# A change to a kernel

A Trainium2 kernel in raw Bass. Each change is traced through the code before it is run; then its result is given, and at the end why.

## The inputs

From the reference program:

~~~python
D_MODEL = 1024
BATCH = 1
SEQ = 512
DEPTH = 2
DEC_BATCH = 8
DEC_SEQ = 1
PAST_LEN = 2048
PAGE_SIZE = 128
MIX_WIDTH = D_MODEL
HEAD_DIM = 64
NSA_WIDTH = MIX_WIDTH // 2
NSA_HEADS = NSA_WIDTH // HEAD_DIM
NSA_KV_HEADS = 2
HEADS_PER_KV = NSA_HEADS // NSA_KV_HEADS
KV_WIDTH = NSA_KV_HEADS * HEAD_DIM
N_BRANCH = 3
CMP_STRIDE = 16
CMP_BLOCK = 2 * CMP_STRIDE
CMP_HIDDEN = HEAD_DIM
SEL_BLOCK = 64
SEL_TOPN = 16
WINDOW = 512
ROPE_THETA = 500000.0
ROPE_DIM = HEAD_DIM // 4
Q_BLOCK = 64
RWKV_WIDTH = MIX_WIDTH - NSA_WIDTH
RWKV_HEAD = 64
RWKV_HEADS = RWKV_WIDTH // RWKV_HEAD
DECAY_LORA = 64
AAA_LORA = 64
GATE_LORA = 128
NSA_PROJ = NSA_WIDTH + 6 * KV_WIDTH + N_BRANCH * NSA_HEADS
RWKV_PROJ = 3 * RWKV_WIDTH + DECAY_LORA + AAA_LORA + GATE_LORA
IN_PROJ = NSA_PROJ + RWKV_PROJ
D_FF = 2816
CONV_WIDTH = 3
NORM_EPS = 1e-6
LNX_EPS = 64e-5
NEG = -1e30
FORCED_SCORE = 1e9
kernel_name = "hybrid_nsa_rwkv7_convffn_step"
~~~

The reference program's inputs, by name, type and shape:

~~~text
x_prompt: float32 [1, 512, 1024]
x_sample: float32 [8, 1, 1024]
cache_kv: float32 [2, 160, 128, 4, 2, 64]
page_table: int32 [8, 16]
state_win: float32 [2, 8, 512, 2, 2, 64]
state_wkv: float32 [2, 8, 8, 64, 64]
state_shift: float32 [2, 8, 1792]
state_conv: float32 [2, 8, 2, 2816]
norm_mix_pre: float32 [2, 1024]
norm_mix_post: float32 [2, 1024]
norm_ffn_pre: float32 [2, 1024]
norm_ffn_post: float32 [2, 1024]
w_in: float32 [2, 1024, 3096]
w_out: float32 [2, 1024, 1024]
cmp_pe: float32 [2, 2, 32, 64]
cmp_w1: float32 [2, 2, 32, 64, 64]
cmp_w2: float32 [2, 2, 64, 64]
rwkv_mu: float32 [2, 1792]
rwkv_w0: float32 [2, 512]
rwkv_w_up: float32 [2, 64, 512]
rwkv_a0: float32 [2, 512]
rwkv_a_up: float32 [2, 64, 512]
rwkv_g_up: float32 [2, 128, 512]
rwkv_k_k: float32 [2, 512]
rwkv_k_a: float32 [2, 512]
rwkv_r_k: float32 [2, 8, 64]
rwkv_lnx_w: float32 [2, 512]
rwkv_lnx_b: float32 [2, 512]
ffn_w_up: float32 [2, 1024, 5632]
ffn_conv_w: float32 [2, 3, 2816]
ffn_conv_b: float32 [2, 2816]
ffn_w_down: float32 [2, 2816, 1024]
~~~

## The kernel

This version passes the check below. Parts that the changes do not touch are left out, as marked.

~~~python
from contextlib import ExitStack
import math
import numpy as np
import concourse.bass as bass
from concourse import mybir
F32 = mybir.dt.float32
F32R = mybir.dt.float32r
I32 = mybir.dt.int32
ALU = mybir.AluOpType
ACT = mybir.ActivationFunctionType
AX = mybir.AxisListType.X
P = 128
D_MODEL, SEQ, DEPTH, DEC, PAST, PAGE = 1024, 512, 2, 8, 2048, 128
HD, HEADS, GROUPS = 64, 8, 2
PER = HEADS // GROUPS
TOK = SEQ + DEC
HALF = TOK // 2
TQ = TOK // 4
KB = D_MODEL // P
PAGES = PAST // PAGE
# ... lines 21 to 23 left out
NCS = (PAST + 1) // STRIDE - 1
# ... lines 25 to 29 left out
RJ = RW // P
RP = 3 * RJ + 2
FF = 2816
FT = FF // P
NT = 10
CH = 64
SC = 128
NQ = SEQ // P
NEG = -1e30
ROWS = DEC * HEADS
QR = 32
LAST_SC = SEQ // SC - 1
QD = DEC // 2
USLOT = 3
ACT_PAGES = 4
EPS, LNX_EPS = 1e-6, 64e-5
C_IN, N_IN = 0, NT + 1 + RP
C_OUT = N_IN
C_UP = C_OUT + KB
C_DOWN = C_UP + 2 * FT
DCH = [(0, 8), (8, 16), (16, FT)]
N_CHUNK = C_DOWN + 3 * KB
# ... lines 52 to 56 left out
NG = FT - PAIRS
# ... lines 58 to 145 left out
MIXED = list(range(RJ, 2 * RJ)) + list(range(RJ))
# ... lines 147 to 150 left out
UNITS = [(t, i, brs) for t in range(NQ) for i in range(PER) for brs in (((0, 1),) if t < NQ // 2 else ((0,), (1,)))]
# ... lines 152 to 158 left out
    for sc in range(SEQ // SC):
# ... lines 160 to 250 left out
        first, last = FIRST[t], FIRST[t + 1] - 1
# ... lines 252 to 326 left out
    for key, _, _, after in smp:
# ... lines 328 to 335 left out
    for key, _, _, after in smp:
# ... lines 337 to 351 left out
def merged_order():
    smp, att = sample_thread(), att_thread()
    rows = (step_thread(), *rwkv_threads(), early_thread(), page_thread(smp), att, smp, load_thread(smp), warm_thread(att))
    at, order = [0] * len(rows), []
# ... lines 356 to 360 left out
            order.append(key)
    return order
def count(names):
    return {n: i + 1 for i, n in enumerate(names.split())}
MM_AT = count("c_scores c_same c_imp win_max_t win_max_b win_den win_turn win_out0 win_out1 "
              "sel_new sel_max_t sel_max_b sel_den sel_turn0 sel_turn1 sel_own sel_out0 sel_out1")
V_AT = count("c_max c_weigh c_impt c_top win_max win_max_r win_nm win_rr win_pt win_add0 win_add1 "
             "sel_bias0 sel_bias1 sel_max sel_max_r sel_nm sel_rr sel_pt0 sel_pt1 sel_own_add sel_add0 sel_add1")
A_AT = count("c_exp win_exp win_vo0 win_vo1 sel_exp sel_vo0 sel_vo1")
U_WK, U_WV = 2 * DEC, 2 * DEC + 2
U_SK, U_SV = U_WV + 2, U_WV + 2 + DEC
# ... lines 372 to 377 stand in the diff
        self.eng, self.sem, self.n = eng, sem, 0
    def go(self, ins):
        self.n += 1
        ins.then_inc(self.sem, 1)
    def settle(self):
        self.eng.wait_ge(self.sem, self.n)
    def do(self, ins):
        self.go(ins)
        self.settle()
    def tell(self, sem):
        self.settle()
        self.eng.sem_inc(sem, 1)
def build(nc, I, O):
    with ExitStack() as ctx:
        def sb(name, shape, dt=F32):
            return ctx.enter_context(nc.sbuf_tensor(name, shape, dt))
# ... lines 394 to 397 left out
        hm = sb("hm", [P, KB, TOK])
# ... lines 399 to 420 left out
        arena = sb("arena", [P, ARENA])
# ... lines 422 to 428 left out
        SKIP = 2 * NG
        def passed(n):
            return n if n < C_UP + 2 * PAIRS else n - SKIP
# ... lines 432 to 435 left out
        def w_high(l, n):
# ... lines 437 to 442 left out
        def w_low(l, n):
# ... lines 444 to 465 left out
        HS, HS_IN = 20480, 8432
# ... lines 467 to 472 left out
        gg = at(RJ, SC)
# ... lines 474 to 476 left out
        rk = at(RJ, SC)
# ... lines 478 to 493 left out
        last = at(RP, 1 + DEC)
# ... lines 495 to 533 left out
        osum = at(ROWS)
# ... lines 535 to 544 left out
        own = more(ROWS)
# ... lines 546 to 577 left out
        sq2 = at(KB, TOK)
# ... lines 579 to 581 left out
        hm_hi = at_bytes("hm_hi", arena_base, HS, [P, KB, TOK])
        hm_lo = at_bytes("hm_lo", arena_base, HS + KB * TOK, [P, KB, TOK])
# ... lines 584 to 648 left out
        ps = ctx.enter_context(nc.psum_tensor("ps", [P, 8, 512], F32))
# ... lines 650 to 660 left out
        S = {n: ctx.enter_context(nc.semaphore(n)) for n in names}
        T = {n: ctx.enter_context(nc.semaphore("rwkv_" + n)) for n in PER_SC}
        c_ready = [ctx.enter_context(nc.semaphore(f"c_ready{i}")) for i in range(USLOT)]
        SL = [{**S, **counted, **layered[l]} for l in range(DEPTH)]
# ... lines 665 to 672 left out
        block = ctx.enter_context(nc.Block())
# ... lines 674 to 676 left out
        def columns(l):
            def C(name, i=None):
                lo, hi = COLS[name]
                return par[:, l, lo:hi] if i is None else par[:, l, lo + i:lo + i + 1]
# ... lines 681 to 687 left out
        def halves(a):
            return a.rearrange("p (h n) -> p h n", h=2)
        def b4(i, n=SC):
            return ps[:, i, 0:RJ * n].rearrange("p (j n) -> p j n", j=RJ)
        wide_read = ps[:, 0:2, :].rearrange("p a (n w) -> p (a n) w", w=WIDE)
        spread = [ps[:, 6 + q // 2, q % 2 * TQ:(q % 2 + 1) * TQ] for q in range(4)]
        STORES, LOADS, SPLITS = 16 * (3 + DEC), 32, 3 * KB + FT
# ... lines 695 to 701 left out
        def landed(eng, l, g, pair):
            place, sems = (val_place, val_in) if pair == "V" else (lambda n: n % 2, gate_in)
            same = [n for n in range(NG) if place(n) == place(g)]
            eng.wait_ge(sems[place(g)], 16 * (l * len(same) + same.index(g) + 2))
        def pair_free(eng, S, l, g, pair, first=3):
            back = 3 if pair == "V" else 2
            if g >= back:
                eng.wait_ge(S["q_pe"], SEVENS * l + SEVEN_AT[g - back, LAST[pair]])
            else:
                eng.wait_ge(S["w_used"], C_UP + first)
        def ring_free(eng, S, l, n):
            if C_DOWN <= n < C_DOWN + RING:
                eng.wait_ge(S["q_pe"], SEVENS * l + SEVEN_AT[NG - 2, "s4"])
            else:
                eng.wait_ge(S["w_used"], passed(n) - RING + 1)
        MERGED = list(S.values()) + list(T.values()) + c_ready
        squared = lambda n, k, h: 3 * KB * (n // 2) + (KB + 2 * k + h + 1 if n % 2 else k + 1)
        HALVES = [(h, slice(h * HALF, (h + 1) * HALF)) for h in range(2)]
# ... lines 720 to 735 left out
        W = ps[:, 6, :]
# ... lines 737 to 741 left out
        def load_unit(eng, kind, l, u, lo=0, hi=PAGES):
            slot, done = slots[u % USLOT], c_ready[u % USLOT]
            if u >= USLOT:
                eng.wait_ge(S["u_used"], u - USLOT + 1)
            if U_WK <= u < U_SK:
                src = I["kwin"] if u < U_WV else I["vwin"]
                h = (u - U_WK) % 2
                eng.dma_start(slot.rearrange("p (b n) -> p b n", b=QD),
                              src[l, QD * h:QD * (h + 1)].rearrange("b p n -> p b n")).then_inc(done, 16)
                return
            if u < U_WK:
                src, first, n = I["kv_cmp"], u * (PAGES // 2), PAGES // 2
            else:
                src, first, n = I["k_sel"] if u < U_SV else I["v_sel"], (u - U_SK) % DEC * PAGES + lo, hi - lo
# ... lines 756 to 759 left out
            for i, r in enumerate(regs):
                eng.dma_start(dst[:, i, :], src[l * N_POOL + r]).then_inc(done, 16)
        @block.sync
        def _(sp):
            for l in range(DEPTH):
                S, before = SL[l], SL[l - 1] if l else None
                def chunk(n):
# ... lines 767 to 772 left out
                    elif before is not None:
                        sp.wait_ge(before["w_used"], passed(N_CHUNK + n) - RING + 1)
# ... lines 775 to 781 left out
                sp.dma_start(par[:, l, :], I["cols"][l]).then_inc(S["params"], 16)
# ... lines 783 to 803 left out
                for i, u in enumerate((0, 1)):
                    sp.wait_ge(S["w_used"], C_OUT - RING + 1 + i)
                    sp.dma_start(w1_in[l][i], I["w1_pairs"][l][:, i * KB * P:(i + 1) * KB * P]).then_inc(S[f"w1s_ready{i}"], 16)
                    load_unit(sp, mybir.EngineType.SP, l, u)
                sp.wait_ge(S["evac_a"], N_IN)
                sp.dma_start(O["shift"][l].rearrange("p (a b) -> p a b", a=RP), last).then_inc(S["shift_stored"], 16)
                sp.wait_ge(S["w_used"], C_OUT)
# ... lines 811 to 814 left out
                for u in range(USLOT, N_UNIT):
                    load_unit(sp, mybir.EngineType.SP, l, u, hi=PAGES if u < U_SK else PAGES - ACT_PAGES)
                    if u == USLOT:
                        sp.wait_ge(S["side_act"], SIDE_ACT["gate_ev"])
                        sp.dma_start(gate_s[:], gates[0:DEC, NQ, :].rearrange("b (h n) -> b h n", n=3)).then_inc(S["gs_ready"], 16)
                        for h in range(2):
                            for r in QROWS:
                                sp.dma_start(gate_r[r, h, :], gates[QD * h:QD * (h + 1), NQ, :].rearrange("b (h n) -> b h n", n=3)).then_inc(S["gs_ready"], 16)
# ... lines 823 to 831 left out
                sp.wait_ge(S["smp_done"], 1)
# ... lines 833 to 867 left out
        def _(pe):
            mmul = nc.tensor.matmul
            pe.wait_ge(ones_ok, 1)
            for l in range(DEPTH):
                S = SL[l]
                def w_wait(n):
                    pe.wait_ge(S["w_lo"], (N_CHUNK - SKIP) * l + passed(n) + (2 if n == C_UP + 1 else 1))
                dense_n = [0]
                def dense_tile(chunks, hi, lo, first=None, middle=None, by_half=False, order=None):
                    b = 2 * (dense_n[0] % 3)
                    if dense_n[0] >= 3:
                        pe.wait_ge(S["evac_a"], dense_n[0] - 2)
                        pe.wait_ge(S["evac_v"], dense_n[0] - 2)
                    for ci, (n, k0, k1) in enumerate(chunks):
                        w_wait(n)
                        apart = by_half and ci == len(chunks) - 1
                        for hs in ((HALVES[0:1], HALVES[1:2]) if apart else (HALVES,)):
                            for at, k in enumerate(order or range(k0, k1), k0):
                                if middle is not None and at == KB // 2 and hs[0][0] == 0:
                                    middle()
                                if first is not None:
                                    pe.wait_ge(S["s_lo"], SPLITS * l + first + at + 1)
                                w = slice((k - k0) * P, (k - k0 + 1) * P)
                                wh, wl = w_high(l, n)[:, w], w_low(l, n)[:, w]
                                for h, cols in hs:
                                    out = ps[:, b + h, 0:HALF]
                                    mmul(out, wh, hi[:, k, cols], start=(at == 0), stop=False)
                                    mmul(out, wh, lo[:, k, cols], start=False, stop=False)
                                    last = mmul(out, wl, hi[:, k, cols], start=False, stop=(ci == len(chunks) - 1 and at == k1 - 1))
                            if apart and hs[0][0] == 0:
# ... lines 898 to 903 stand in the diff
                    pe.wait_ge(S["evac_v"], dense_n[0] - 2)
                    w_wait(NT)
                    for k in range(KB):
                        for q, r in enumerate(QROWS):
                            last = mmul(ps[r, b, 0:TQ], gate_weights(l)[:, k, :], x[:, k, q * TQ:(q + 1) * TQ], start=(k == 0), stop=(k == KB - 1))
                    last.then_inc(S["w_used"], 1)
                    dense_n[0] += 1
                def dense_front(n, hi, lo, first, catch, sums):
                    banks = [2 * ((dense_n[0] + i) % 3) for i in range(FRONT)]
                    if dense_n[0]:
                        pe.wait_ge(S["evac_a"], dense_n[0])
                        pe.wait_ge(S["evac_v"], dense_n[0])
                    def high(i, k):
                        if k == 0:
                            w_wait(n + i)
                        w = slice(k * P, (k + 1) * P)
                        for h, cols in HALVES:
                            mmul(ps[:, banks[i] + h, 0:HALF], w_high(l, n + i)[:, w], hi[:, k, cols], start=(k == 0), stop=False)
                            last = mmul(ps[:, banks[i] + h, 0:HALF], w_low(l, n + i)[:, w], hi[:, k, cols], start=False, stop=False)
# ... lines 923 to 929 left out
                    for k in range(KB):
                        pe.wait_ge(S["s_hi"], SPLITS * l + first + k + 1)
# ... lines 932 to 936 left out
                    for k in range(KEEP):
                        pe.wait_ge(S["s_lo"], SPLITS * l + first + k + 1)
# ... lines 939 to 941 left out
                    for i in range(FRONT):
                        for k in range(KEEP, KB):
                            pe.wait_ge(S["s_lo"], SPLITS * l + first + k + 1)
                            last = low(i, k)
                        last.then_inc(S["w_used"], 1)
                    dense_n[0] += FRONT
                norm_n = [4 * l]
                def norm_part(src, k):
                    for q, r in enumerate(QROWS):
                        if q % 2 == 0:
                            pe.wait_ge(S["norm_sq"], squared(norm_n[0], k, q // 2))
                        last = mmul(ps[r, 6, 0:TQ], ones[:, 0:QR], src[:, k, q * TQ:(q + 1) * TQ], start=(k == 0), stop=(k == KB - 1))
                    if k == KB - 1:
                        last.then_inc(S["norm_mm"], 1)
                        norm_n[0] += 1
# ... lines 957 to 964 left out
                def turn_over(n):
                    b = 2 * (dense_n[0] % 3)
                    pe.wait_ge(S["evac_a"], dense_n[0] - 2)
                    pe.wait_ge(S["evac_v"], dense_n[0] - 2)
                    for _ in range(n):
                        mmul(ps[:, b, 0:P], ones[:], ones[:], start=True, stop=True)
                def beside(r):
# ... lines 972 to 978 left out
                    elif r <= 7:
                        if r == 1:
                            pe.wait_ge(S["evac_v"], NT)
# ... lines 982 to 1015 left out
                pe.wait_ge(S["evac_a"], N_IN)
                pe.wait_ge(S["evac_v"], N_IN)
# ... lines 1018 to 1020 left out
                def decay_products(n, b, decay, ready, done):
# ... lines 1022 to 1025 left out
                    last.then_inc(done, 1)
                def rate_products(n, b, rate, ready, done):
# ... lines 1028 to 1031 left out
                    last.then_inc(done, 1)
                def gate_products(n, b, gate, ready, done):
# ... lines 1034 to 1037 left out
                    last.then_inc(done, 1)
# ... lines 1039 to 1084 left out
                def rwkv(sc, stage):
# ... lines 1086 to 1099 left out
                    elif stage[0] in ("pairb", "pairk"):
                        c, src = stage[1], bt if stage[0] == "pairb" else kt
# ... lines 1102 to 1120 left out
                    elif stage[0] == "tm":
                        n = stage[1]
                        src = (bt, kt, y)[n]
# ... lines 1124 to 1225 left out
                def att(n, step):
# ... lines 1227 to 1258 left out
                    elif step == "values":
# ... lines 1260 to 1262 left out
                        cols = slice(i * P, (i + 1) * P)
# ... lines 1264 to 1271 left out
                        last.then_inc(S["pv"], 1)
                ssel, pt_s, w2s, hid, part2, cube = ssels[l], pts[l], w2ss[l], hids[l], part2s[l], cubes[l]
                def sample(step, n):
# ... lines 1275 to 1298 left out
                    elif step == "c_same":
                        pe.wait_ge(S["ss_v"], V_AT["c_weigh"])
                        mmul(W[0:NCS, 0:ROWS], pcs[0:ROWS, 0:NCS], K("same", ROWS), start=True, stop=True)
                        nc.tensor.transpose(W[0:NCS, ROWS:2 * ROWS], pcg[0:ROWS, 0:NCS], ident[0:ROWS, 0:ROWS]).then_inc(S["ss_mm"], 1)
                    elif step == "c_imp":
                        if n == 0:
                            pe.wait_ge(S["ss_v"], V_AT["c_impt"])
# ... lines 1306 to 1310 left out
                    elif step == "win_k":
                        pe.wait_ge(S["kw_new"], n + 1)
                        if n == 0:
                            pe.wait_ge(S["ss_v"], V_AT["c_top"])
# ... lines 1315 to 1319 left out
                    elif step == "sel_k":
                        b = n % QD
                        if b == 0:
                            pe.wait_ge(S["ss_v"], V_AT["sel_bias0" if n else "win_add1"])
# ... lines 1324 to 1327 left out
                    elif step == "sel_new":
                        pe.wait_ge(S["ss_v"], V_AT["sel_bias1"])
# ... lines 1330 to 1334 left out
                    elif step in ("win_max_t", "sel_max_t"):
                        pe.wait_ge(S["ss_v"], V_AT[step[:-2]])
                        nc.tensor.transpose(W[0:2, 256:256 + P], sm[:, 0:2], ident).then_inc(S["ss_mm"], 1)
                    elif step in ("win_max_b", "sel_max_b"):
                        pe.wait_ge(S["ss_v"], V_AT[step[:-1] + "r"])
# ... lines 1340 to 1343 left out
                    elif step == "win_turn":
                        pe.wait_ge(S["ss_v"], V_AT["win_rr"])
# ... lines 1346 to 1348 left out
                    elif step == "sel_turn":
                        pe.wait_ge(S["ss_v"], V_AT["sel_pt0" if n else "sel_rr"])
# ... lines 1351 to 1353 left out
                    elif step == "sel_own":
                        pe.wait_ge(S["ss_v"], V_AT["sel_pt1"])
                        mmul(W[:, 0:ROWS], ones[:], diag.rearrange("p h r -> p (h r)"), start=True, stop=True).then_inc(S["ss_mm"], 1)
                    elif step == "win_v":
                        pe.wait_ge(S["ss_v"], V_AT["win_add0" if n else "win_pt"])
# ... lines 1359 to 1363 left out
                    elif step == "sel_v":
                        b, half = n % QD, n // QD
                        if b == 0:
                            pe.wait_ge(S["ss_v"], V_AT["sel_add0" if n else "sel_own_add"])
                        slot = unit_landed(pe, U_SV + n).rearrange("p (j k n) -> p j k n", j=4, k=4)
                        for k in range(4):
                            for j, r in enumerate(QROWS):
                                last = mmul(W[r, b * P:(b + 1) * P], pt_s[:, half, k, r], slot[:, j, k, :], start=(k == 0), stop=(k == 3))
                        last.then_inc(S["u_used"], 1)
                    elif step in ("win_out", "sel_out"):
                        pe.wait_ge(S["ss_a"], A_AT[step[0:3] + f"_vo{n}"])
                        for b in range(QD):
                            last = mmul(W[:, b * HEADS:(b + 1) * HEADS], vo[:, b, :], K("rep")[:, b * HEADS:(b + 1) * HEADS], start=True, stop=True)
                        last.then_inc(S["ss_mm"], 1)
                for side, n, step in PAIRED:
                    if side == "smp":
                        sample(step, n)
                    elif side == "rs":
                        one_step(step)
                    elif side == "warm":
                        pe.wait_ge(S["pt_ev"], len(UNITS))
                        mmul(ps[:, 4, :], ones[:], K("scan"), start=True, stop=True)
                    elif side == "pages":
# ... lines 1387 to 1395 stand in the diff
                turn_over(6)
                norm_spread()
                turn_over(9)
                dense_front(C_UP, hm_hi, hm_lo, 2 * KB, 0, lambda: norm(sq2))
                for m in range(FRONT, 2 * PAIRS):
                    dense_tile([(C_UP + m, 0, KB)], hm_hi, hm_lo)
                def product(q):
                    g, name = SEVEN[q]
                    by, letter = SEVEN_X[name]
                    pe.wait_ge(S["q_lo"], SPLIT_COUNT * l + TWINS + PREPARED_AT[PAIR[name], g])
                    if name == "a11":
                        if g < 2:
                            pe.wait_ge(S["evac_v"], dense_n[0] - 2 + g)
# ... lines 1409 to 1442 left out
        def _(act):
# ... lines 1444 to 1449 left out
            for l in range(DEPTH):
                S, C, before = SL[l], columns(l), SL[l - 1] if l else None
# ... lines 1452 to 1459 left out
                def norm_out(n):
                    act.wait_ge(S["norm_b"], 4 * l + n)
                    A(rstd[:, 0, :], ps[:, 6, 0:HALF], ACT.Copy).then_inc(S["norm_e"], 1)
                def split_w(*chunks):
                    for n in chunks:
                        if l + n // N_CHUNK < DEPTH and n != NT:
                            act.wait_ge(*w_landed(l, n))
                            if n >= RING and n not in (FRONT, C_UP + FRONT) and n != C_UP + 2:
                                ring_free(act, S, l, n)
                            A(w_high(l, n), w_place(l, n), ACT.Copy).then_inc(S["w_hi"], 1)
                def split_s(dst, src, k):
                    A(dst[:, k, :], src[:, k, :], ACT.Copy).then_inc(S["s_hi"], 1)
                def scaled_split(dst, g, sq_dst, ready, chunks):
                    for k in range(KB + 1):
                        if k < KB:
# ... lines 1475 to 1477 left out
                            A(dst[:, k, :], x[:, k, :], ACT.Copy, scale=C(g, k)).then_inc(S["s_hi"], 1)
                        if k:
                            A(sq_dst[:, k - 1, :], x[:, k - 1, :], ACT.Square).then_inc(S["norm_sq"], 1)
                def evac_squared(dst, sq_dst, m, last):
                    n = n_dense[0]
                    act.wait_ge(*((S["w_used"], tile_done(n)) if m < KB - 1 else (S["half"], last)))
                    A(sq_dst[:, m, 0:HALF], ps[:, 2 * (n % 3), 0:HALF], ACT.Square).then_inc(S["norm_sq"], 1)
                    A(dst[:, m, 0:HALF], ps[:, 2 * (n % 3), 0:HALF], ACT.Copy).then_inc(S["evac_a"], 1)
                    act.wait_ge(S["w_used"], tile_done(n))
                    A(sq_dst[:, m, HALF:TOK], ps[:, 2 * (n % 3) + 1, 0:HALF], ACT.Square).then_inc(S["norm_sq"], 1)
# ... lines 1488 to 1499 left out
                def beside(r):
# ... lines 1501 to 1505 left out
                    elif r == 1:
                        act.wait_ge(S["evac_v"], NT)
# ... lines 1508 to 1528 left out
                for m in range(N_IN):
                    if m and next_chunk(m) < N_IN:
                        split_w(*next_chunks(m))
                    if m == NT:
                        act.wait_ge(S["evac_v"], NT + 1)
                        o.go(A(gate_rows[0:24, :], gate_rows[0:24, :], ACT.Tanh, scale=0.5))
                        o.tell(S["side_act"])
                    if m > NT:
                        act.wait_ge(S["evac_v"], m + 1)
                        A(last[:, m - NT - 1, :], raw[:, (m - NT - 1) % 2, SEQ:1 + TOK], ACT.Copy).then_inc(S["evac_a"], 1)
                    else:
                        act.sem_inc(S["evac_a"], 1)
# ... lines 1541 to 1576 left out
                def rwkv(sc, stage):
# ... lines 1578 to 1633 left out
                    elif stage == "gcopy":
                        act.wait_ge(*at_sc("gl_mm", 1))
                        if sc:
                            act.wait_ge(T["done"], sc)
# ... lines 1638 to 1677 left out
                def att(n, step):
                    one, both = (UNITS[n][0] + 1) * P, len(UNITS[n][2])
                    w = one * both
                    if step == "cdone":
                        act.wait_ge(S["at_mm"], 2 * n + 2)
                        for half in range(2):
                            o.go(A(pcp[0:NCP, 4 * half:4 * half + 4, :], ps[0:NCP, 4 + half, :].rearrange("p (h n) -> p h n", h=4), ACT.Copy))
                        o.tell(S["pcp_ok"])
                    elif step == "heads":
                        act.wait_ge(S["pv"], FIRST[n + 1])
                        o.go(A(hm[:, 0:PER, n * P:(n + 1) * P], b4(7), ACT.Copy))
                        o.tell(S["o_ev"])
                    elif step == "cexp":
                        act.wait_ge(S["pc_sub"], n + 1)
                        o.go(A(pc, pc, ACT.Exp))
                        o.tell(S["pc_exp"])
                    elif step == "exp":
                        act.wait_ge(S["mx"], n + 1)
                        if n:
                            act.wait_ge(S["pt_mm"], n)
                        for q in range(GROUPS * both):
                            g, cols = q // both, slice(q % both * one, (q % both + 1) * one)
                            o.go(A(pp[:, g, cols], ps[:, 4 + g, cols], ACT.Exp, bias=nm[:, q:q + 1], accum_out=sums[:, q:q + 1]))
                        o.tell(S["ex"])
                    elif step == "evac":
                        act.wait_ge(S["pt_mm"], n + 1)
                        if n:
                            act.wait_ge(S["pv"], n)
                        o.go(A(ppt[:, :, 0:w], ps[:, 4:6, 0:w], ACT.Copy))
                        o.tell(S["pt_ev"])
                def sample(step, n):
# ... lines 1709 to 1716 left out
                    elif step == "c_exp":
                        act.wait_ge(S["ss_v"], V_AT["c_max"])
                        o.go(A(pcs[0:ROWS, 0:NCS], W[0:ROWS, 0:NCS], ACT.Exp, bias=sm[0:ROWS, 0:1], accum_out=sm[0:ROWS, 1:2]))
                        o.tell(S["ss_a"])
                    elif step == "win_exp":
                        act.wait_ge(S["ss_v"], V_AT["win_nm"])
# ... lines 1723 to 1725 left out
                    elif step == "sel_exp":
                        act.wait_ge(S["ss_v"], V_AT["sel_nm"])
# ... lines 1728 to 1731 left out
                    elif step in ("win_vo", "sel_vo"):
                        act.wait_ge(S["u_used"], U_WV + n + 1 if step == "win_vo" else U_SV + QD * (n + 1))
                        o.go(A(vo.rearrange("p b n -> p (b n)"), W, ACT.Copy, scale=sm[:, 10 + n:11 + n]))
                        o.tell(S["ss_a"])
                for side, n, step in PAIRED:
                    if side == "smp":
                        sample(step, n)
                    elif side == "rs":
                        one_step(step)
                    elif side == "warm":
                        pass
                    elif side == "pages":
                        load_unit(act, mybir.EngineType.Activation, l, n, lo=PAGES - ACT_PAGES)
                    elif side == "early":
# ... lines 1746 to 1762 stand in the diff
                        split_w(C_UP + 2)
                    split_w(C_OUT + m + 2)
                    evac_squared(hf, sq2, m, 2 * l + 1)
                norm_root(2)
                scaled_split(hm_hi, "ffn_pre", sq2, lambda k: (S["norm_h"], k + 1), {})
                norm_root(3)
                table_for(ACT.Gelu_apprx_tanh)
                split_w(C_UP + FRONT)
                norm_out(3)
                split_w(*range(C_UP + FRONT + 1, C_UP + 2 * FRONT))
                def high(pair, g):
                    if g >= 2:
                        act.wait_ge(S["q_pe"], SEVENS * l + SEVEN_AT[g - 2, LAST[pair]])
                    else:
                        act.wait_ge(S["w_used"], C_UP + (2 * PAIRS if g else 3))
                    if pair == "A":
                        landed(act, l, g, pair)
                    else:
                        act.wait_ge(S["q_sum"], 4 * (NG * l + g) + SUMMED[pair])
                    A(high_pair(g, pair), full_pair(l, g, pair)[0], ACT.Copy).then_inc(S["q_hi"], 1)
                def seed(kind, g):
                    bank = lambda letter: ps[:, seven_bank(g, letter), 0:HALF]
                    if kind == "b":
# ... lines 1786 to 1788 left out
                        dst, src = bank("b"), bank("a")
                    elif kind == "c":
# ... lines 1791 to 1793 left out
                        else:
                            act.wait_ge(S["evac_v"], N_IN + KB + 2 * PAIRS)
                        dst, src = bank("c"), bank("b")
                    elif kind == "p7":
# ... lines 1798 to 1800 left out
                        dst, src = p7_copy[g % 2], bank("e")
                    else:
# ... lines 1803 to 1805 left out
                        dst, src = u4_copy[g % 2], bank("c")
                    A(dst, src, ACT.Copy, scale=-1.0 if kind in ("b", "u4") else 1.0).then_inc(S["q_seed"], 1)
                def tap(i):
                    if i < PAIRS:
                        act.wait_ge(S["evac_v"], N_IN + KB + 2 * i + 1)
# ... lines 1811 to 1813 left out
                    A(cv[:, i % 2, 0:SEQ], gx[:, i % 2, 0:SEQ], ACT.Identity, scale=C("cw0", i), bias=C("cb", i)).then_inc(S["q_tap"], 1)
                    A(cv[:, i % 2, SEQ:TOK], cprev[:, i, 0, :], ACT.Copy).then_inc(S["q_tap"], 1)
# ... lines 1816 to 1824 left out
                def twin_high(i):
                    act.wait_ge(S["q_twin"], l + 1)
                    A(t_hi[:, i, :, :], tf[:, i, :, :], ACT.Copy, scale=1.0 if i else -1.0).then_inc(S["q_hi"], 1)
# ... lines 1828 to 1835 left out
                for m in range(2 * PAIRS):
# ... lines 1837 to 1839 left out
                    act.sem_inc(S["evac_a"], 1)
# ... lines 1841 to 1895 left out
        def _(pool):
# ... lines 1897 to 1906 left out
            for l in range(DEPTH):
                S = SL[l]
                def last_rows(i):
                    if i < PAIRS:
                        pool.wait_ge(S["evac_v"], N_IN + KB + 2 * i + 1)
# ... lines 1912 to 1922 left out
        def _(dve):
# ... lines 1924 to 1928 left out
            for l in range(DEPTH):
                S, C, before = SL[l], columns(l), SL[l - 1] if l else None
# ... lines 1931 to 1939 left out
                def evac(dst, m, norm):
                    n = n_dense[0]
                    dve.wait_ge(S["norm_sq"], squared(4 * l + norm - 1, m, 1))
                    v.tensor_copy(dst[:, m, HALF:TOK], ps[:, 2 * (n % 3) + 1, 0:HALF]).then_inc(S["evac_v"], 1)
                    n_dense[0] += 1
                def evac_scaled(dst, rows=P):
                    n = n_dense[0]
                    dve.wait_ge(S["w_used"], tile_done(n))
                    v.tensor_tensor(halves(dst), bank2(2 * (n % 3))[0:rows], halves(rs)[0:rows], MUL).then_inc(S["evac_v"], 1)
                    n_dense[0] += 1
                def split_w(*chunks):
                    for n in chunks:
                        if n == NT:
                            dve.wait_ge(*w_landed(l, n))
                            v.tensor_tensor(gate_weights(l), gate_weights(l), wide(C("mix_pre"), QR), MUL).then_inc(S["w_lo"], 1)
                        elif l + n // N_CHUNK < DEPTH:
                            n_split[0] += 1
                            dve.wait_ge(S["w_hi"], n_split[0])
                            v.tensor_tensor(w_low(l, n), w_place(l, n), w_high(l, n), SUB).then_inc(S["w_lo"], 1)
                def split_s(dst, src, hi, blocks, first=0):
                    for k in blocks if isinstance(blocks, list) else range(first, blocks):
                        n_split[1] += 1
                        dve.wait_ge(S["s_hi"], n_split[1])
                        v.tensor_tensor(dst[:, k, :], src[:, k, :], hi[:, k, :], SUB).then_inc(S["s_lo"], 1)
# ... lines 1964 to 1967 left out
                        v.scalar_tensor_tensor(dst[:, k, :], x[:, k, :], C(g, k), hi[:, k, :], MUL, SUB).then_inc(S["s_lo"], 1)
# ... lines 1969 to 2025 left out
                def token_shift(q, m):
                    own, mixed = raw[:, q % 2, :], pr[:, q, :]
                    if q == 0:
                        dve.wait_ge(S["lora_ok"], 32)
                    if q >= 2:
                        dve.wait_ge(S["evac_a"], m - 1)
                    o.settle()
                    evac_scaled(own[:, 1:1 + TOK])
                    dve.wait_ge(S["evac_v"], m + 1)
# ... lines 2035 to 2038 left out
                for m in range(N_IN):
# ... lines 2040 to 2045 left out
                    elif m == NT:
                        dve.wait_ge(S["w_used"], tile_done(NT))
# ... lines 2048 to 2066 left out
                dve.wait_ge(S["evac_v"], N_IN)
# ... lines 2068 to 2124 left out
                        o.do(v.tensor_tensor(kk_s, kk_s, wide(C("lnw"), DEC), MUL))
                        o.go(v.tensor_tensor(kk_s, kk_s, wide(C("lnb"), DEC), ADD))
# ... lines 2127 to 2139 left out
                def rwkv(sc, stage):
# ... lines 2141 to 2211 left out
                        dve.wait_ge(*at_sc("ds_mm", c + 1))
                        o.do(v.tensor_tensor(state[:], state[:], ps[:, 0, RJ * CH:2 * RJ * CH].rearrange("p (j n) -> p j n", j=RJ), ADD))
                        o.go(v.tensor_tensor(state[:], state[:], pend[:, sc % 2, :, c:c + 1].to_broadcast((P, RJ, CH)), MUL))
                        o.tell(T["s_ok"])
                    elif stage == "vrec":
                        dve.wait_ge(*at_sc("var_mm", 1))
                        own, mm = (cvar, ps[:, 2, 0:2 * RJ]) if sc == LAST_SC else (bt, b4(3))
                        o.do(v.tensor_scalar(own, mm, LNX_EPS, None, ADD))
                        dve.sem_inc(T["var_v"], 1)
                        o.go(v.reciprocal(own, own))
                        o.tell(T["var_v"])
                    elif stage == "out" and sc == LAST_SC:
                        dve.wait_ge(*at_sc("var_mm", 2))
# ... lines 2225 to 2235 stand in the diff
                        dve.wait_ge(*at_sc("rkb", 1))
                        o.do(v.tensor_tensor(y, y, bt, MUL))
                        o.do(v.tensor_tensor(y, y, rk, ADD))
                        o.go(v.tensor_tensor(hm[:, RJ:2 * RJ, sc * SC:(sc + 1) * SC], y, gg, MUL))
                        o.tell(T["done"])
                def att(n, step):
                    t, i, brs = UNITS[n]
                    w, both = (t + 1) * P, len(brs)
                    parts = lambda a: a.rearrange("p g (b n) -> p g b n", b=both)
                    four = lambda a: a[:, 0:GROUPS * both].rearrange("p (g b) -> p g b", g=GROUPS)
                    if step == "cmask":
                        dve.wait_ge(S["at_mm"], 2 * n + 1)
                        lo = CONST["cmask"][0] + n * NCP
                        mask = cst[:, lo:lo + NCP].unsqueeze(1).unsqueeze(1).to_broadcast((P, GROUPS, PER, NCP))
                        o.do(v.tensor_tensor(pc.rearrange("p (g i) n -> p g i n", g=GROUPS), ps[:, 4:6, 0:PER * NCP].rearrange("p g (i n) -> p g i n", i=PER), mask, ADD))
                        o.do(v.tensor_reduce(cm[:, 0, :], pc, AX, MAX))
                        o.do(v.tensor_scalar(cm[:, 0, :], cm[:, 0, :], NEG / 10, None, MAX))
                        o.go(v.tensor_tensor(pc, pc, wide(cm[:, 0, :], NCP), SUB))
                        o.tell(S["pc_sub"])
                    elif step == "cweigh":
                        dve.wait_ge(S["pc_exp"], n + 1)
                        o.do(v.tensor_reduce(cm[:, 1, :], pc, AX, ADD))
                        o.do(v.tensor_scalar(cm[:, 1, :], cm[:, 1, :], 1e-30, None, MAX))
                        o.do(v.reciprocal(cm[:, 2, :], cm[:, 1, :]))
                        o.do(v.tensor_tensor(cm[:, 2, :], cm[:, 2, :], gates[:, n, 0:24:3], MUL))
                        o.go(v.tensor_tensor(pc, pc, wide(cm[:, 2, :], NCP), MUL))
                        o.tell(S["pc_ok"])
                    elif step == "mask":
                        dve.wait_ge(S["sc_mm"], n + 1)
                        unit = parts(ps[:, 4:6, 0:both * w])
                        d = unit[:, :, :, t * P:w]
                        o.do(v.tensor_tensor(d, d, K("causal").unsqueeze(1).unsqueeze(1).to_broadcast((P, GROUPS, both, P)), ADD))
                        o.go(v.tensor_reduce(four(nm), unit, AX, MAX, negate=True))
                        o.tell(S["mx"])
                    elif step == "weigh":
                        dve.wait_ge(S["ex"], n + 1)
                        o.do(v.tensor_scalar(four(sums), four(sums), 1e-30, None, MAX))
                        o.do(v.reciprocal(four(rr), four(sums)))
                        gate = gates[:, t, :].rearrange("p (g i b) -> p g i b", g=GROUPS, i=PER)[:, :, i, 1 + brs[0]:1 + brs[0] + both]
                        o.do(v.tensor_tensor(four(rr), four(rr), gate, MUL))
                        unit = parts(pp[:, :, 0:both * w])
                        o.go(v.tensor_tensor(unit, unit, four(rr).unsqueeze(3).to_broadcast((P, GROUPS, both, w)), MUL))
                        o.tell(S["sc_v"])
# ... lines 2279 to 2286 left out
                def sample(step, n):
# ... lines 2288 to 2326 left out
                    elif step == "c_impt":
                        dve.wait_ge(S["ss_mm"], MM_AT["c_same"])
                        heads = W[0:NCS, 0:ROWS].rearrange("p (h r) -> p h r", h=2)
# ... lines 2330 to 2385 left out
                    elif step == "sel_rr":
# ... lines 2387 to 2393 left out
                        o.tell(S["ss_v"])
                    elif step == "win_pt":
# ... lines 2396 to 2398 left out
                        o.tell(S["ss_v"])
                    elif step == "sel_pt":
                        dve.wait_ge(S["ss_mm"], MM_AT[f"sel_turn{n}"])
                        o.go(v.tensor_copy(pt_s[:, n, :, :].rearrange("p k n -> p (k n)"), W))
                        o.tell(S["ss_v"])
                    elif step == "sel_own_add":
                        dve.wait_ge(S["ss_mm"], MM_AT["sel_own"])
                        own_value(7, float(D_MODEL // 4), W[:, 0:ROWS])
                        o.tell(S["ss_v"])
                    elif step in ("win_add", "sel_add"):
                        dve.wait_ge(S["ss_mm"], MM_AT[step[0:3] + f"_out{n}"])
# ... lines 2410 to 2421 stand in the diff
                    elif side == "rs":
                        one_step(step)
                    elif side in ("pages", "warm"):
                        pass
                    elif side == "early":
                        if step == "wlo":
                            split_w(C_OUT)
                    else:
# ... lines 2430 to 2438 stand in the diff
                        split_w(C_UP + 2)
                    split_w(C_OUT + m + 2)
                    evac(hf, m, 2)
                def add_normed(src, g, i, chunk=None):
                    dve.wait_ge(S["evac_a"], n_dense[0])
                    dve.wait_ge(S["norm_b"], 4 * l + i)
                    n = o.n
                    ahead = 0 if chunk is None else 1
                    for k in range(KB + ahead):
                        if k < KB:
                            o.go(v.scalar_tensor_tensor(halves(src[:, k, :]), halves(src[:, k, :]), C(g, k), bank2(6), MUL, MUL))
                        d = k - ahead
                        if d >= 0:
                            dve.wait_ge(S["v_own"], n + d + 1)
                            v.tensor_tensor(x[:, d, :], x[:, d, :], src[:, d, :], ADD).then_inc(S["norm_h"], 1)
                        if chunk is not None and k == 2:
                            split_w(chunk)
                def conv_sample():
                    first, tmp = cprev[:, :, 0, :], hm[:].rearrange("p k t -> p (k t)")[:, 0:FT * DEC].rearrange("p (n b) -> p n b", n=FT)
# ... lines 2458 to 2494 left out
                def low(pair, g):
                    dve.wait_ge(S["q_hi"], SPLIT_COUNT * l + TWINS + PREPARED_AT[pair, g])
                    dve.wait_ge(S["q_sum"], 4 * (NG * l + g + 1))
                    full, lo = full_pair(l, g, pair)
                    v.tensor_tensor(lo, full, high_pair(g, pair), SUB).then_inc(S["q_lo"], 1)
                def gate_half(g, h):
# ... lines 2501 to 2505 left out
                    v.tensor_tensor(gx[:, i % 2, 2 + h * HALF:2 + (h + 1) * HALF], ps[:, seven_bank(g, letter), 0:HALF], rstd[:, h, :], MUL).then_inc(S["q_gate"], 1)
                def val_second(g):
                    dve.wait_ge(S["q_seed"], SEEDS * l + 4 * g + 4)
                    dve.wait_ge(S["ffn_h"], FT * l + PAIRS + g - 1)
                    v.tensor_tensor(val_sum[g % 2][:, 1, :], u4_copy[g % 2], ps[:, seven_bank(g, "e"), 0:HALF], SUB).then_inc(S["q_val"], 1)
                def val_first(g):
                    dve.wait_ge(S["q_seed"], SEEDS * l + 4 * g + 3)
                    dve.wait_ge(S["q_pe"], SEVENS * l + SEVEN_AT[g, "a22"])
                    v.tensor_tensor(val_sum[g % 2][:, 0, :], ps[:, seven_bank(g, "b"), 0:HALF], p7_copy[g % 2], ADD).then_inc(S["q_val"], 1)
# ... lines 2515 to 2526 left out
                def conv_third(i):
                    o.settle()
                    v.scalar_tensor_tensor(cv[:, i % 2, :], gx[:, i % 2, 2:2 + TOK], C("cw2", i), cv[:, i % 2, :], MUL, ADD).then_inc(S["ffn_c"], 1)
                def ffn_out(g):
# ... lines 2531 to 2533 left out
                    v.tensor_tensor(halves(hf[:, i, :]), halves(cv[:, i % 2, :]), val_sum[g % 2], MUL).then_inc(S["ffn_h"], 1)
# ... lines 2535 to 2538 left out
                for i in range(PAIRS):
# ... lines 2540 to 2542 left out
                    dve.wait_ge(S["w_used"], tile_done(n))
# ... lines 2544 to 2575 left out
                    dve.wait_ge(S["w_used"], tile_done(n))
                    o.do(v.tensor_tensor(halves(hf[:, i, :]), halves(cv[:, i % 2, :]), bank2(2 * (n % 3)), MUL))
                    dve.sem_inc(S["evac_v"], 1)
# ... lines 2579 to 2674 left out
def kernel(x_prompt, x_sample, cache_kv, page_table, state_win, state_wkv, state_shift, state_conv,
# ... lines 2676 to 2689 left out
    cols = {"mix_pre": norm_mix_pre, "mix_post": norm_mix_post, "ffn_pre": norm_ffn_pre, "ffn_post": norm_ffn_post,
# ... lines 2691 to 2698 left out
        "cols": np.concatenate([tiles(arr(cols[n])) for n in COLS], 2),
# ... lines 2700 to 2715 left out
    arrays, I, O = {}, {}, {}
    for name, a in inputs.items():
        a = np.ascontiguousarray(a)
        arrays["in_" + name] = a
        I[name] = nc.dram_tensor("in_" + name, a.shape, mybir.dt.from_np(a.dtype), kind="ExternalInput").ap()
# ... lines 2721 to 2736 left out
~~~

## The check

Each version is built for the chip and then run in the instruction-level simulator with its race detector on. The run must end, and the outputs must be finite and agree with the reference within bounds. A version can fail by a data race, a semaphore race, a deadlock, NaN or inf, wrong values, a read of memory that it has not written, or a refusal by the build. The simulator fills memory that was never written with NaN and refuses most reads of bytes that still belong to an earlier tile.

## Change 1, to the kernel above

~~~diff
--- before.py
+++ after.py
@@ -372,6 +372,7 @@
 N_UNIT = U_SV + DEC
 ROPED = (4, 0, 1, 2, 3, 6, 8)
 UNIT_DMAS = [PAGES // 2] * U_WK + [1] * 4 + [PAGES] * (2 * DEC)
+LAST_HEADS = NQ - 1
 PAIRED = merged_order()
 class Order:
     def __init__(self, eng, sem):
@@ -898,6 +899,43 @@
                                 last.then_inc(S["half"], 1)
                         last.then_inc(S["w_used"], 1)
                     dense_n[0] += 1
+                def out_tile(m):
+                    b = 2 * (dense_n[0] % 3)
+                    pe.wait_ge(S["evac_a"], dense_n[0] - 2)
+                    pe.wait_ge(S["evac_v"], dense_n[0] - 2)
+                    dense_n[0] += 1
+                    block = lambda w, k: w(l, C_OUT + m)[:, k * P:(k + 1) * P]
+                    return block, [(ps[:, b + h, 0:HALF], cols) for h, cols in HALVES]
+                def first_out_tile():
+                    block, halves = out_tile(0)
+                    w_wait(C_OUT)
+                    for at in range(KB + 1):
+                        if at < KB:
+                            k = MIXED[at]
+                            pe.wait_ge(S["s_hi"], SPLITS * l + KB + at + 1)
+                            for out, cols in halves:
+                                mmul(out, block(w_high, k), hm_hi[:, k, cols], start=(at == 0), stop=False)
+                                mmul(out, block(w_low, k), hm_hi[:, k, cols], start=False, stop=False)
+                        if at:
+                            k = MIXED[at - 1]
+                            pe.wait_ge(S["s_lo"], SPLITS * l + KB + at)
+                            for out, cols in halves:
+                                last = mmul(out, block(w_high, k), hm_lo[:, k, cols], start=False, stop=(at == KB))
+                    last.then_inc(S["w_used"], 1)
+                def second_out_tile():
+                    block, halves = out_tile(1)
+                    pe.wait_ge(S["w_hi"], (N_CHUNK - SKIP) * l + passed(C_OUT + 1) + 1 - (l + 1))
+                    for at, k in enumerate(MIXED):
+                        if at == KB // 2:
+                            norm_part(sq2, 0)
+                        for out, cols in halves:
+                            mmul(out, block(w_high, k), hm_hi[:, k, cols], start=(at == 0), stop=False)
+                            mmul(out, block(w_high, k), hm_lo[:, k, cols], start=False, stop=False)
+                    w_wait(C_OUT + 1)
+                    for at, k in enumerate(MIXED):
+                        for out, cols in halves:
+                            last = mmul(out, block(w_low, k), hm_hi[:, k, cols], start=False, stop=(at == KB - 1))
+                    last.then_inc(S["w_used"], 1)
                 def gate_tile():
                     b = 2 * (dense_n[0] % 3)
                     pe.wait_ge(S["evac_a"], dense_n[0] - 2)
@@ -1387,9 +1425,11 @@
                         pass
                     else:
                         (rwkv if side == "rwkv" else att)(n, step)
+                first_out_tile()
                 pe.wait_ge(S["mixed"], l + 1)
-                for m in range(KB):
-                    dense_tile([(C_OUT + m, 0, KB)], hm_hi, hm_lo, KB if m == 0 else None,
+                second_out_tile()
+                for m in range(2, KB):
+                    dense_tile([(C_OUT + m, 0, KB)], hm_hi, hm_lo, None,
                                middle=(lambda k=m - 1: norm_part(sq2, k)) if m else None, by_half=m == KB - 1, order=MIXED)
                 turn_over(3)
                 norm_part(sq2, KB - 1)
@@ -1746,17 +1786,25 @@
                         if step == "whi":
                             act.wait_ge(S["u_used"], U_SV + 6)
                             split_w(C_OUT)
+                    elif step == "heads" and n == LAST_HEADS:
+                        pass
                     else:
                         (rwkv if side == "rwkv" else att)(n, step)
-                act.wait_ge(T["done"], LAST_SC + 1)
                 act.wait_ge(S["rs_out"], 1)
+                act.wait_ge(S["pv"], len(UNITS))
                 for at, k in enumerate(MIXED):
+                    if at < RJ:
+                        act.wait_ge(T["done"], LAST_SC + 1 + at)
                     if at == RJ:
-                        act.wait_ge(S["smp_done"], 1)
-                        o.settle()
-                    if at == KB - 2:
-                        split_w(C_OUT + 1)
+                        att(LAST_HEADS, "heads")
+                        act.wait_ge(S["ss_v"], V_AT["sel_add1"])
+                        for g in range(GROUPS):
+                            r = slice(g * HD, (g + 1) * HD)
+                            own = osum[r, :].rearrange("p (b h) -> p h b", h=HEADS)[:, g * PER:(g + 1) * PER, :]
+                            o.go(A(hm[r, 0:PER, SEQ:TOK], own, ACT.Copy))
+                        o.tell(S["smp_done"])
                     split_s(hm_hi, hm, k)
+                split_w(C_OUT + 1)
                 act.wait_ge(S["shift_stored"], 16 * (l + 1))
                 for m in range(KB):
                     if m == KB - 1:
@@ -2225,11 +2273,12 @@
                         for j in range(RJ):
                             o.go(v.scalar_tensor_tensor(y[:, j, :], y[:, j, :], C("lnw", j), b4(2)[:, j, :], MUL, MUL))
                         o.settle()
-                        for j in range(RJ):
-                            o.go(v.scalar_tensor_tensor(y[:, j, :], rk[:, j, :], C("lnb", j), y[:, j, :], ADD, ADD))
-                        o.settle()
-                        o.go(v.tensor_tensor(hm[:, RJ:2 * RJ, sc * SC:(sc + 1) * SC], y, gg, MUL))
-                        o.tell(T["done"])
+                        for pair in ((0, 1), (2, 3)):
+                            for j in pair:
+                                o.go(v.scalar_tensor_tensor(y[:, j, :], rk[:, j, :], C("lnb", j), y[:, j, :], ADD, ADD))
+                            o.settle()
+                            for j in pair:
+                                v.tensor_tensor(hm[:, RJ + j, sc * SC:(sc + 1) * SC], y[:, j, :], gg[:, j, :], MUL).then_inc(T["done"], 1)
                         split_s(hm_lo, hm, hm_hi, MIXED[0:1])
                     elif stage == "out":
                         dve.wait_ge(*at_sc("var_a", 1))
@@ -2410,12 +2459,6 @@
                         part = osum[:, QR * n:QR * (n + 1)]
                         o.go(v.tensor_tensor(part, part, W[:, 0:QR], ADD))
                         o.tell(S["ss_v"])
-                    elif step == "smp_done":
-                        for g in range(GROUPS):
-                            r = slice(g * HD, (g + 1) * HD)
-                            src = osum[r, :].rearrange("p (b h) -> p h b", h=HEADS)[:, g * PER:(g + 1) * PER, :]
-                            o.go(v.tensor_copy(hm[r, 0:PER, SEQ:TOK], src))
-                        o.tell(S["smp_done"])
                 for side, n, step in PAIRED:
                     if side == "smp":
                         sample(step, n)
@@ -2430,9 +2473,8 @@
                         (rwkv if side == "rwkv" else att)(n, step)
                 o.tell(S["phase_ok"])
                 dve.sem_inc(S["mixed"], 1)
-                split_s(hm_lo, hm, hm_hi, MIXED[1:KB - 2])
+                split_s(hm_lo, hm, hm_hi, MIXED[1:])
                 split_w(C_OUT + 1)
-                split_s(hm_lo, hm, hm_hi, MIXED[KB - 2:])
                 dve.wait_ge(S["shift_stored"], 16 * (l + 1))
                 for m in range(KB):
                     if m == KB - 1:
~~~

### Trace

1. The hunks, in order.
 - `LAST_HEADS = NQ - 1` = 512/128 - 1 = 3.
 - PE gains `out_tile`, `first_out_tile` and `second_out_tile`: PSUM pairs by `dense_n`, waits on s_hi, s_lo, w_hi, w_lo, increments of w_used.
 - The PE loop puts tile 0 before the `mixed` wait, and `dense_tile` starts at m=2.
 - ACT skips "heads" for n=3 in the loop. After it, ACT waits rs_out, pv and stepped T["done"], runs that "heads", copies `osum` into hm, tells smp_done, and does `split_w(C_OUT + 1)` last.
 - DVE, last sc: T["done"] gets four increments instead of one, by column pair.
 - DVE loses the "smp_done" step.
 - DVE does all of `MIXED[1:]` before `split_w(C_OUT + 1)`.

2. PE banks. N_IN = NT+1+RP = 10+1+14 = 25, so dense_n is 25 at tile 0. 25%3=1 gives b=2, banks 2 and 3. Tile 1: 26%3=2, banks 4 and 5. Tile 2: banks 0 and 1. The evac waits are 23 and 24. The last dense tile in banks 4 and 5 was tile 23, which needs evac 24, and 26-2 = 24 matches.

3. Tile 0 now runs before `mixed`. Can it collide in bank 2 with DVE, which reads `b4(2)` in the last "out"? The first matmul waits for s_hi = SPLITS*l+KB+1. ACT issues that split after `act.wait_ge(T["done"], LAST_SC + 1 + at)`, value 4. DVE gives the fourth increment only after the `b4(2)` instructions and `o.settle()`, so those reads are complete. In the printed lines attention works in banks 4, 5 and 7, and samples in 6. Bank 3 has no printed reader in the last sc, since `own, mm` takes bank 2 there. The one-step thread is covered by rs_out as far as its lines show.

4. Does tile 0 accumulate properly? at=0 starts both halves in separate banks with w_high·hi, then adds w_low·hi. at=1 adds block MIXED[1]'s two products and MIXED[0]'s w_high·hm_lo after s_lo KB+1. At at=8 only the lo product of MIXED[7] runs, with stop=True. That is all three products for eight blocks. The start flag clears only the 2 KiB bank of its own half.

5. Tile 1's w_hi wait. ACT never increments w_hi for NT. Through C_OUT+1 of layer l the count is (N_CHUNK-SKIP)*l - l + (C_OUT+2) - 1. The code's `passed(C_OUT + 1) + 1 - (l + 1)` plus the base is C_OUT+2-l-1 plus the base: equal. The C_UP+2 chunk is taken out of order only later in a layer, and a whole earlier layer counts the same. w_wait(C_OUT+1) precedes the w_low reads. stop lands on the last low product.

6. `norm_part(sq2, 0)` in the middle of tile 1 waits for the squares of tile 0. ACT makes them in `evac_squared` for m=0, after `split_w(C_OUT + 1)`, shift_stored and `split_w(C_OUT + 2)`. None of these depends on tile 1 finishing beyond what the old middle=norm_part(…,0) for m=1 required. Bank 6 is quiet because `mixed` follows DVE's last `sel_add`.

7. T["done"] by hand. sc 0..2 give 3. The last sc gives 4, 5, 6, 7 for hm blocks 4, 5, 6, 7. MIXED is 4,5,6,7,0,1,2,3, and ACT waits 4+at for at=0..3: exact. All increments come from DVE: the first three are `sem_inc`s issued before the last four, and those four sit on compute instructions, whose queue is strict FIFO in the Trainium skill's PSUM page, so no other increment can meet the wait. Waits in left-out lines cannot be checked.

8. The pairs: `o.go` for j=0,1, settle, two multiplications; then j=2,3 write y columns 2 and 3 while the multiplications touch 0 and 1. Disjoint, and settled before the second pair's reads. The following `split_s(..., MIXED[0:1])` waits s_hi, which follows done>=4, so hm block 4 is complete. DVE blocks here until ACT leaves its loop, as it did before.

9. Does the new pv wait create a cycle with that block? The removed in-loop heads waited `FIRST[n + 1]`, for n=3 every unit, so ACT already needed that value before its first split. The same demand is now met later in ACT's queue. The wait also orders PE's last value reads before the hm_hi writes into the arena. No cycle with DVE arises.

10. ACT can write hm_hi block 4 at done=4, while DVE still reads y and gg for columns 1 to 3 and rk for columns 2 and 3. Do they share bytes? hm_hi block 4 lies at word 20480+4*520=22560 up to 23080. The placements of `gg`, `rk` and y depend on left-out lines. This stays open, without a shown overlap.

11. smp_done now comes from ACT. The old DVE step came after sel_add1, which settles in `o.tell(S["ss_v"])`; the replacement is `act.wait_ge(S["ss_v"], V_AT["sel_add1"])`, the last name of V_AT. DVE tells it after settling, so osum is final. The view `own` is [64, 4, 8], matching hm[r, 0:4, 512:520]. It is an SBUF to SBUF ACT copy starting at partition 0 or 64, legal. `o.tell` settles heads and copies before `split_s` of block 0.

12. DVE may meanwhile write hm_lo blocks 5 to 7, words 24640+2600=27240 to 28800, while ACT reads osum; earlier DVE itself read osum first. Whether osum lies there is in left-out lines. hm_lo blocks 0 to 3 and hm_hi blocks 0 to 3 come after the osum read in any case, through s_hi and `o.tell`.

13. Bank 7 is read by heads late. Dense tiles use 0 to 5; after these heads `spread` first touches bank 7 in the norm after the output tiles, all of which need s_hi from ACT after its settled heads. A hidden in-loop wait for that fourth value cannot be excluded, but bank 7's next values user is in the next layer.

14. DVE order is s_lo for seven blocks, then w_lo for C_OUT+1. ACT order is all eight s_hi, then w_hi. The ACT ring wait asks only for old w_used values. PE's tile 0 needs just s_hi, s_lo and w_lo(C_OUT). No cycle. With its branch gone, DVE ignores "smp_done".

15. Names: `block` and `halves` in `out_tile` and its callers are local to those functions. `own` becomes local to the ACT body; no printed ACT line uses the outer tensor `own`. Clears of MERGED must already have followed ACT's old post-loop waits on T["done"], rs_out and smp_done, so the later smp_done increment sits in an already protected place.

16. No certain fault emerges. The riskiest new access is PE writing bank 2 before `mixed`, closed by `act.wait_ge(T["done"], LAST_SC + 1 + at)` behind DVE's settle. What remains is an arena overlap for hm_hi block 4 or hm_lo blocks 5 to 7, which would be a data race. The version is expected to pass, with that residual risk.

Verdict before the run: it passes the check (chance of passing: 70 in 100).

### Result

The version passed the check. It also gave the right result on a Trainium2 chip.

## Why change 1 passed

A near version failed with a data race:

~~~text
RaceCondition: Single-core race (core 0)
WRITE(hm_hi_58) without proper synchronization with prior op READ(arena) which is PE instruction #4399, but this WRITE is only synchronized with PE instructions through #4398.
Prior Instruction I-10821 :  PE Matmult wait:S[pt_ev]>=24 out=[dt.float32@ps_set+3968:[[4096, 64], [1, 128]]] in=[dt.float32@arena_set+24829:[[30880, 128], [1, 128]], dt.float32@arena_set+23072:[[30880, 128], [1, 64]]] start_tensor_calc=False stop_tensor_calc=False tile_size=(128, 64) tile_position=(0, 0) 
[cut]
~~~

From that version to this one:

~~~diff
--- before.py
+++ after.py
@@ -1792,4 +1792,5 @@
                         (rwkv if side == "rwkv" else att)(n, step)
                 act.wait_ge(S["rs_out"], 1)
+                act.wait_ge(S["pv"], len(UNITS))
                 for at, k in enumerate(MIXED):
                     if at < RJ:
@@ -2270,8 +2271,8 @@
                     elif stage == "out" and sc == LAST_SC:
                         dve.wait_ge(*at_sc("var_mm", 2))
+                        for j in range(RJ):
+                            o.go(v.scalar_tensor_tensor(y[:, j, :], y[:, j, :], C("lnw", j), b4(2)[:, j, :], MUL, MUL))
+                        o.settle()
                         for pair in ((0, 1), (2, 3)):
-                            for j in pair:
-                                o.go(v.scalar_tensor_tensor(y[:, j, :], y[:, j, :], C("lnw", j), b4(2)[:, j, :], MUL, MUL))
-                            o.settle()
                             for j in pair:
                                 o.go(v.scalar_tensor_tensor(y[:, j, :], rk[:, j, :], C("lnb", j), y[:, j, :], ADD, ADD))
~~~

Skipping the in-loop `heads` also drops ACT's wait on `pv` before its first split into `hm_hi`. The replacement is `act.wait_ge(S["pv"], len(UNITS))`. UNITS has 4+4+8+8 = 24 entries, and the near version's message shows a PE read with `wait:S[pt_ev]>=24`, so a value product of the last unit. Its output offset 3968 is bank 7, column 384. It reads arena words 23072 to 23135. `hm_hi` starts at 20480, so block 4, the first of `MIXED`, covers 22560 to 23079 and overlaps eight of those words. The message does not give the block of the write; block 4 is likely. `rs_out` and `T["done"]` order none of these products. In the kernel before the change, `heads` with `FIRST[n + 1]` protected the bytes.

The rule is from the message: a write must be synchronized with the last PE read of the same bytes.

The second differing hunk guards another place. Now every `b4(2)` read is settled before the first `done` increment, which releases PE's tile 0 into bank 2. In the near version the second pair still read `b4(2)` after `done` reached 4; the message shown does not report that conflict. The Trainium skill's PSUM page says such a meeting raises an error on silicon.

The trace in hindsight. The forecast was right. Step 9 decided it: the `pv` wait "orders PE's last value reads before the hm_hi writes", which is what the near version lacked. Step 3 closes the bank 2 risk. Recounted: 25%3 = 1 gives banks 2 and 3; the w_hi wait is 26-l plus the base; `done` runs 4 to 7; hm_lo blocks 5 to 7 are words 27240 to 28799. Steps 10, 12 and 13 left doubts on hidden placements and a hidden `o_ev` wait; the simulator run reports no such race or hang. Steps 14 (the size of RING) and 15 (where the clears stand) rested on left-out lines or a guess.

To carry over. When a step is moved or skipped on an engine that later overwrites shared arena bytes, list the waits that go with it and check that one still covers the last PE read of those bytes. When a completion count is split, check that the first increment still follows every read of the bank it releases.
